# A change to a kernel

A Trainium2 kernel in raw Bass. Each change is traced through the code before it is run; then its result is given, and at the end why.

## The inputs

From the reference program:

~~~python
D_MODEL = 1024
BATCH = 1
SEQ = 512
DEPTH = 1
HEAD_DIM = 64
NSA_HEADS = 8
NSA_KV_GROUPS = 2
NSA_GROUP = NSA_HEADS // NSA_KV_GROUPS
NSA_WIDTH = NSA_HEADS * HEAD_DIM
NSA_KV_WIDTH = NSA_KV_GROUPS * HEAD_DIM
CMP_BLOCK = 32
CMP_STRIDE = 16
CMP_SPAN = CMP_BLOCK // CMP_STRIDE
CMP_HIDDEN = 256
SLC_BLOCK = 64
SLC_RATIO = SLC_BLOCK // CMP_STRIDE
SLC_TOPK = 16
OVERLAP_W = (1, 2, 2, 2, 1)
WINDOW = 512
WIN_QBLOCK = 128
REL_BUCKETS = 32
REL_MAX_DIST = 128
RWKV_HEADS = 8
RWKV_WIDTH = RWKV_HEADS * HEAD_DIM
LORA_W = 64
LORA_A = 64
LORA_G = 128
GN_EPS = 64e-5
D_FF = 2816
CONV_WIDTH = 3
RMS_EPS = 1e-6
NEG_INF = -1e30
FORCE = 1e9
RWKV_SIZES = (RWKV_WIDTH, RWKV_WIDTH, RWKV_WIDTH, LORA_W, LORA_A, LORA_G)
RWKV_IN_WIDTH = sum(RWKV_SIZES)
RWKV_SPLITS = tuple(np.cumsum(RWKV_SIZES)[:-1].tolist())
IN_WIDTH = sum(IN_SIZES)
IN_SPLITS = tuple(np.cumsum(IN_SIZES)[:-1].tolist())
A_HEADS = 8
A_HEAD_DIM = 64
A_WIDTH = A_HEADS * A_HEAD_DIM
IDX_HEADS = 8
B_HEADS = 4
def setup_inputs(seed=0):
    out = dict(first_inputs(seed))
    for name, value in second_inputs(seed + 1).items():
        if name != "x":
            out[name + "_2"] = value
    return out
def setup_inputs(seed=0):
    import zlib
    import numpy as np
    out = dict(_drawn_inputs(seed))
    spreads = {}
    factors = {'q_norm_g': 2.877,
     'cmp_pe_k': 3.638,
     'rwkv_w2': 3.032,
     'rwkv_ln_b': 5.189,
     'norm1_g_2': 3.024,
     'q_norm_g_2': 8.0,
     'k_norm_g_2': 8.0,
     'gla_out_norm_g_2': 6.266,
     'norm2_g_2': 3.37,
     'b_router_group_2': 8.0,
     'b_router_expert_2': 12.098}
    for name, (base, spread) in spreads.items():
        noise = np.random.default_rng([zlib.crc32(name.encode()), seed]).standard_normal(out[name].shape)
        drawn = base * np.exp(spread * noise) if base else spread * noise
        out[name] = jnp.asarray(drawn.astype(out[name].dtype))
    for name, factor in factors.items():
        out[name] = (out[name] * factor).astype(out[name].dtype)
    return out
~~~

## The kernel

This version passes the check below. Parts that the changes do not touch are left out, as marked.

~~~python
import math
from contextlib import ExitStack
import numpy as np
import concourse.bass as bass
from concourse import mybir
F32 = mybir.dt.float32
F32R = mybir.dt.float32r
BF16 = mybir.dt.bfloat16
I32 = mybir.dt.int32
U32 = mybir.dt.uint32
ALU = mybir.AluOpType
ACT = mybir.ActivationFunctionType
AX = mybir.AxisListType.X
P = 128
S, D = 512, 1024
TT = S // P
KD = D // P
NEG = -1e30
TAKEN = -3e38
RMS_EPS = 1e-6
DH, NH, NG, NR = 64, 8, 2, 4
KVW = NG * DH
CB, CS, CHID = 32, 16, 256
NC = S // CS - CB // CS + 1
# ... lines 25 to 34 left out
FT = DFF // P
# ... lines 36 to 49 left out
XG, XE, NE, DE = 4, 8, 32, 256
HB = 64
# ... lines 52 to 58 stand in the diff
    return np.where(n < 16, n, np.minimum(large, 31))
def level_mask(m):
# ... lines 61 to 86 left out
    where, at = {}, 0
# ... lines 88 to 99 left out
    def then_inc(self, sem, n):
        return self
SILENT = Silent()
class Engine:
    def __init__(self, e=None):
        self.e, self.seen = e, {}
    def wait_ge(self, *tokens):
        for t in tokens:
            if t is None:
                continue
            if isinstance(t, list):
                self.wait_ge(*t)
                continue
            sem, value = t
            if self.seen.get(sem.name, 0) < value:
                self.seen[sem.name] = value
                if self.e is not None:
                    self.e.wait_ge(sem, value)
    def matmul(self, out, lhsT, rhs, start=True, stop=True, skip_group_check=False):
        return SILENT
    def transpose(self, out, in_, ident):
        return SILENT
    def activation(self, out, in_, func, **kw):
        return SILENT
    def tensor_tensor(self, out, x, y, op):
        return SILENT
    def tensor_scalar(self, out, x, s1, op0, s2=None, op1=None):
        if self.e is None:
            return SILENT
        if op1 is None:
            return self.e.tensor_scalar(out, x, s1, None, op0)
        return self.e.tensor_scalar(out, x, s1, s2, op0, op1)
    def scalar_tensor_tensor(self, out, x, s, y, op0, op1):
        return SILENT
# ... lines 134 to 139 left out
    def tensor_copy(self, out, x):
        return SILENT
    def tensor_reduce(self, out, x, op):
        return SILENT if self.e is None else self.e.tensor_reduce(out, x, AX, op)
    def reciprocal(self, out, x):
        return SILENT if self.e is None else self.e.reciprocal(out, x)
    def memset(self, out, value):
        return SILENT
# ... lines 148 to 156 left out
        return SILENT if self.e is None else self.e.dma_start(out, in_, allow_slow_non_contiguous=slow)
    def dma_start_where(self, cond, out, in_):
        return SILENT if self.e is None else self.e.dma_start(out, in_, cond=cond)
# ... lines 160 to 166 left out
        return 0 if self.e is None else self.e.value_load(ap, min_val=least, max_val=most)
# ... lines 168 to 186 left out
        self.jobs = []
# ... lines 188 to 198 left out
    for _ in steps:
        pass
class Sems:
    def __init__(self, K, name):
        self.pe, self.act, self.dve, self.pool = (
            K.sem(f"{name}_{what}") for what in ("sums", "scalar", "vector", "gpsimd"))
class Box:
    pass
class Plan:
    def __init__(self, nc, ctx, w, where):
        self.nc, self.ctx, self.w, self.where = nc, ctx, w, where
        self.names, self.events, self.free, self.place = {}, {}, {}, {}
        self.prior, self.total, self.rings, self.counting = {}, {}, {}, True
# ... lines 212 to 219 left out
    def sb(self, ctx, name, shape, dt=F32):
        return ctx.enter_context(self.nc.sbuf_tensor(self.fresh(name), shape, dt))
    def sbs(self, ctx, name, n, shape, dt=F32):
        return [self.sb(ctx, f"{name}{i}", shape, dt) for i in range(n)]
    def c(self, name):
        lo, hi = self.where[name]
        return self.consts[:, lo:hi]
    def done(self, sem, *key, frees=(), step=1):
        n = self.count[sem.name] = self.count.get(sem.name, 0) + step
        if self.counting:
            assert key not in self.events, key
            self.events[key] = (sem, n)
            for k in frees:
                self.free.setdefault(k, []).append((sem, n))
            self.total[sem.name] = (sem, n)
        else:
            assert self.events[key] == (sem, n), key
        return sem, step
# ... lines 238 to 242 left out
    def at(self, *key):
        return self.events.get(key) if self.counting else self.events[key]
# ... lines 245 to 248 left out
    def end(self, *stages):
        return [self.total.get(s.name) for S in stages for s in (S.pe, S.act, S.dve, S.pool)]
    def take(self, ring, *key):
        slots = self.rings[ring]
        n = self.turns.get(ring, 0)
        self.turns[ring] = n + 1
        t = slots[n % len(slots)]
        before = self.holder.get(t.name)
        self.holder[t.name] = key
        self.place[key], self.prior[key] = t, before
        return t, self.freed(before)
def spread(ap, m, axis=2):
    shape = list(ap.shape)
    return ap.unsqueeze(axis).broadcast_to(shape[:axis] + [m] + shape[axis:])
def reversed_(ap):
    (pstep, p), (step, n) = ap.ap
    return bass.AP(tensor=ap.tensor, offset=ap.offset + step * (n - 1), ap=[[pstep, p], [-step, n]])
def tiles(ap, n=TT):
    return ap.rearrange("p (n t) -> p n t", n=n)
def sums(pe, out, lhs, rhs, n):
    for k in range(n):
        i = pe.matmul(out, lhs(k), rhs(k), start=(k == 0), stop=(k == n - 1))
    return i
# ... lines 272 to 283 left out
def norm_square(act, K, N, t):
    done, at = K.done, K.at
    ss, rc, rs = (N.st[:, 4 * t + j:4 * t + j + 1] for j in (0, 2, 3))
# ... lines 287 to 291 left out
    for half in range(2):
# ... lines 293 to 298 left out
def norm_row(dve, K, N, t):
    done, at = K.done, K.at
    ss, ms, rc, rs = (N.st[:, 4 * t + j:4 * t + j + 1] for j in range(4))
# ... lines 302 to 306 left out
    dve.scalar_tensor_tensor(N.rows[t][:, :], K.x[:, t, :], rs, N.gain[:, :], ALU.mult, ALU.mult).then_inc(*done(N.S.dve, N.name, "row", t))
def norm_out(dve, K, N, t):
    for half in range(2):
        at_ = (slice(None), slice(half * 4, half * 4 + 4), slice(t * P, (t + 1) * P))
# ... lines 311 to 318 left out
    for half in range(2):
        b, before = K.take("banks", N.name, t, half)
# ... lines 321 to 329 left out
def head_slots(tmp, n):
    return [tmp[(3 * n + j) % len(tmp)] for j in range(3)]
# ... lines 332 to 339 left out
def head_raw_vector(dve, K, H, n, width=S):
    dve.wait_ge(K.at(H.name, "head", n), head_slot_free(K, H, n, 0))
    dve.tensor_copy(head_slots(H.tmp, n)[0][:, 0:width], head_bank(K, H, n)[:, 0:width]).then_inc(
        *K.done(H.S.dve, H.name, "head raw", n, frees=[(H.name, "head", n)]))
def head_square_scalar(act, K, H, n, width=S):
# ... lines 345 to 352 stand in the diff
def head_scale_scalar(act, K, H, n, width=S):
    e = head_slots(H.tmp, n)[2]
    b = K.place.get((H.name, "sum", n), K.banks[0])
    act.wait_ge(K.at(H.name, "squares summed", n), head_slot_free(K, H, n, 2))
    act.activation(e[:, 0:width], b[:, 0:width], ACT.Ln, scale=1.0 / DH, bias=K.c("eps")).then_inc(
        *K.done(H.S.act, H.name, "log", n, frees=[(H.name, "sum", n)]))
    act.wait_ge(K.at(H.name, "log", n))
    act.activation(e[:, 0:width], e[:, 0:width], ACT.Exp, scale=-0.5).then_inc(*K.done(H.S.act, H.name, "scale", n))
def head_norm_vector(dve, K, H, n, out, gain, width=S):
    raw, _, e = head_slots(H.tmp, n)
    dve.wait_ge(K.at(H.name, "scale", n))
    dve.scalar_tensor_tensor(out, raw[:, 0:width], gain, e[:, 0:width], ALU.mult, ALU.mult).then_inc(
        *K.done(H.S.dve, H.name, "normed", n))
# ... lines 366 to 369 left out
    for j, (lo, hi) in enumerate(((0, 512), (512, 640))):
        b, before = K.take("banks", H.name, "bias", j)
# ... lines 372 to 374 left out
    for j, (lo, hi) in enumerate(((0, 512), (512, 640))):
# ... lines 376 to 389 left out
def attention_tensor(pe, K, A, side):
    done, at = K.done, K.at
    units = attention_units(A)
    def scores(m):
        two = []
        for n in (2 * m, 2 * m + 1):
# ... lines 396 to 402 stand in the diff
            if not masked:
                last.then_inc(*done(A.S.pe, A.name, "score", n))
        for n, B, i, h, out, w, masked in two:
            if masked:
                pe.wait_ge(B.mask_ready(i))
                pe.matmul(out, B.eye, B.mask(i), start=False, stop=True).then_inc(*done(A.S.pe, A.name, "score", n))
    def turn(n):
        br, i, h = units[n]
        b, before = K.take(A.turn_banks, A.name, "turn", n)
        pe.wait_ge(at(A.name, "prob", n), before)
# ... lines 413 to 415 left out
    def combine(n):
        br, i, h = units[n]
        if n % (4 * len(A.head_pairs)) in (0, 2):
            A.sum_bank[br, i] = K.take(A.value_banks, A.name, "values", br, i)
        b, before = A.sum_bank[br, i]
# ... lines 421 to 436 left out
def attention_scalar(act, K, A, side):
    done, at = K.done, K.at
    units = attention_units(A)
    for m in range(len(units) // 2 + 3):
        for n in (2 * m, 2 * m + 1):
            if n < len(units):
                br, i, h = units[n]
# ... lines 444 to 456 left out
def attention_vector(dve, K, A, side):
    done, at = K.done, K.at
    units = attention_units(A)
    for m in range(len(units) // 2 + 3):
        for n in (2 * m, 2 * m + 1):
            if n < len(units):
                br, i, h = units[n]
# ... lines 464 to 478 left out
        if 0 <= n < len(units) and last_of_rows(A, n):
            br, i, _ = units[n]
# ... lines 481 to 487 left out
        b, before = K.take("banks", name, "out", f)
# ... lines 489 to 498 left out
def nsa_memory(K, outer):
    M = Box()
    M.S, M.name = Sems(K, "nsa"), "nsa"
    M.small, M.relb_in, M.dist_in, M.shift, M.bias_out, M.bias_in = (
        K.sem(f"nsa_{n}_in") for n in ("small", "relb", "dist", "shift", "bias_store", "bias"))
    M.qT = K.sb(outer, "qT", [P, NR, S])
    M.ksT, M.kwT = K.sb(outer, "ksT", [P, S]), K.sb(outer, "kwT", [P, S])
    M.vs, M.vw = K.sb(outer, "vs", [P, TT, KVW]), K.sb(outer, "vw", [P, TT, KVW])
    M.x2 = K.oaT[:, :, :].rearrange("p (j g) t -> p j g t", j=2)
    M.gate = K.sb(outer, "nsa_gate", [P, TT, 3 * NH])
    M.big = K.sb(outer, "nsa_bias", [P, NH, 512])
# ... lines 510 to 532 stand in the diff
    M.cf = [K.sb(outer, f"coef{j}", [P, TT, 2, NH]) for j in range(2)]
    A.sc, A.pr, A.pt = (K.sbs(outer, f"nsa_{x}", n, [P, S]) for x, n in (("s", 4), ("p", 5), ("t", 4)))
    A.st = K.sb(outer, "nsa_stat", [P, 2, TT, 2, NH])
    A.big, A.sum_bank, A.fill = M.big, {}, 2
    A.score_banks, A.turn_banks, A.value_banks = "three score banks", "inner turn banks", "inner value banks"
    A.bias_ready = lambda: K.end(M.S)
    A.head_pairs = [(r, NR + r) for r in range(NR)]
    A.branches = []
    for j, (kT, vv) in enumerate(((M.ksT, M.vs), (M.kwT, M.vw))):
        B = Box()
        B.q = lambda h: M.qT[(h // NR) * DH:(h // NR + 1) * DH, h % NR, :]
# ... lines 544 to 550 stand in the diff
        cf, s = M.cf[br], M.att_o[(br * TT + (3, 0, 2, 1).index(i)) % 2]
        dve.reciprocal(cf[:, i, 0, :], sums_).then_inc(*done(A.S.dve, "nsa", "over", br, i))
        dve.wait_ge(at("nsa", "over", br, i))
        dve.tensor_tensor(cf[:, i, 1, :], cf[:, i, 0, :], M.gate[:, i, 1 + br:3 * NH:3], ALU.mult).then_inc(
            *done(A.S.dve, "nsa", "weight", br, i))
# ... lines 556 to 565 stand in the diff
    def project(key, v, col, *after):
        b, before = K.take("banks", *key)
        pe.wait_ge(before, *after)
        sums(pe, b[:, :], lambda k: v[:, k, col:col + P], lambda k: hT[:, k, :], KD).then_inc(*done(S_.pe, *key))
    def values(name, v, col, n):
        b, before = K.take("banks", "nsa", name)
# ... lines 572 to 588 left out
    b, before = K.take("banks", "nsa", "gate rows")
# ... lines 590 to 592 left out
    b, before = K.take("banks", "nsa", "gate")
    pe.wait_ge(before, at("nsa", "gate rows out"))
    for t in range(TT):
        i = pe.transpose(b[:, t * 24:(t + 1) * 24], M.gate_rows[:, t * P:(t + 1) * P], K.c("ident")[0:24, 0:24])
    i.then_inc(*done(S_.pe, "nsa", "gate"))
    bias_tensor(pe, K, M)
    b, before = K.take("banks", "nsa", "pe")
    pe.wait_ge(before, at("nsa", "small"))
    for j in range(2):
# ... lines 602 to 614 stand in the diff
        b, before = K.take("banks", "nsa", "head", 2 + r)
        pe.wait_ge(before)
        sums(pe, b[:, :], lambda k: v[:, k, r, :, :].rearrange("p g d -> p (g d)"), lambda k: hT[:, k, :], KD).then_inc(
# ... lines 618 to 668 stand in the diff
    M, done, at = K.nsa, K.done, K.at
    S_ = M.S
    def bank(*key):
        return K.place.get(key, K.banks[0])
    n = 0
    for half in range(2):
        for j, name in enumerate(("q_norm_g", "k_norm_g")):
            act.dma_start(M.gains[half * DH:(half + 1) * DH, j:j + 1], K.w[name].rearrange("o d -> d o"), slow=True).then_inc(
                *K.landed(M.small, "nsa", "gain", half, j))
        act.dma_start(M.w2k[:, :, half, :], rows_of(K.w["cmp_w2_k"])).then_inc(*K.landed(M.small, "nsa", "w2k", half))
# ... lines 679 to 682 left out
    def copied(out, key, src, func=ACT.Copy):
# ... lines 684 to 689 left out
    copied(M.vs[:, :, :], ("nsa", "vs"), tiles(bank("nsa", "vs")[:, :]))
    head_square_scalar(act, K, M, 1)
    head_scale_scalar(act, K, M, 1)
    copied(M.vw[:, :, :], ("nsa", "vw"), tiles(bank("nsa", "vw")[:, :]))
    act.wait_ge(at("nsa", "gate rows"))
    act.activation(M.gate_rows[:, :], bank("nsa", "gate rows")[0:24, :], ACT.Copy).then_inc(
        *done(S_.act, "nsa", "gate rows out", frees=[("nsa", "gate rows")]))
    copied(M.gate[:, :, :], ("nsa", "gate"), tiles(bank("nsa", "gate")[:, 0:96]), ACT.Sigmoid)
    act.wait_ge(at("nsa", "inner"))
    act.activation(M.hid[:, 1, :], M.hid[:, 2, :], ACT.Tanh, scale=math.sqrt(2 / math.pi)).then_inc(*done(S_.act, "nsa", "tanh"))
    for r in range(NR):
# ... lines 701 to 716 stand in the diff
    M, done, at = K.nsa, K.done, K.at
    S_ = M.S
    def bank(*key):
        return K.place.get(key, K.banks[0])
    dve.wait_ge(at("nsa", "small"))
    dve.tensor_scalar(M.gains[:, 0:1], M.gains[:, 0:1], DH ** -0.5, ALU.mult).then_inc(*done(S_.dve, "nsa", "gains"))
    dve.wait_ge(at("nsa", "gains"))
    gq, gk = M.gains[:, 0:1], M.gains[:, 1:2]
# ... lines 725 to 730 left out
    dve.tensor_copy(M.peT[:, :, :], bank("nsa", "pe")[:, 0:32].rearrange("p (j m) -> p j m", j=2)).then_inc(
        *done(S_.dve, "nsa", "peT", frees=[("nsa", "pe")]))
    dve.wait_ge(at("nsa", "peT"), at("nsa", "shifted"))
    for j in range(2):
        for g in range(NG):
# ... lines 736 to 746 stand in the diff
    dve.tensor_tensor(x3, x3, x, ALU.mult).then_inc(*done(S_.dve, "nsa", "x3"))
    dve.wait_ge(at("nsa", "x3"))
    dve.scalar_tensor_tensor(inner, x3, 0.044715, x, ALU.mult, ALU.add).then_inc(*done(S_.dve, "nsa", "inner"))
    dve.wait_ge(at("nsa", "tanh"))
    dve.scalar_tensor_tensor(act_, x3, 1.0, x, ALU.add, ALU.mult).then_inc(*done(S_.dve, "nsa", "twice"))
# ... lines 752 to 826 stand in the diff
        t, before = K.take("weights", *key)
        sp.wait_ge(before)
        for n, (out, src) in enumerate(parts(t)):
# ... lines 830 to 848 left out
    M = Box()
    M.S = Sems(K, "rwkv")
    M.rows_in = K.sem("rwkv_rows_in")
    M.mu, M.vec = K.sb(ctx, "mu", [P, 14]), K.sb(ctx, "rwkv_vec", [P, 8, 4])
    K.mixed = K.sb(ctx, "rw_mixed", [P, 14, S])
    M.rows = K.mixed[0:46, 13, 0:P]
    M.lor, M.xg = K.mixed[:, 0, :], K.mixed[:, 1, :]
    M.RKV = [[K.mixed[:, 2 + 3 * f + j, :] for j in range(3)] for f in range(4)]
    K.rings["rw banks"], K.rings["side banks"] = K.banks[0:6], K.banks[6:8]
    x = K.x[:, :, :].rearrange("p t d -> p (t d)")
    K.p1 = [x[:, j * (S + 1):(j + 1) * (S + 1)] for j in range(3)]
    M.mix_tmp = [x[:, 3 * (S + 1) + j * S:3 * (S + 1) + (j + 1) * S] for j in range(2)]
    M.small = K.sem("rwkv_small_in")
    M.w2a2, M.g2 = K.sb(ctx, "w2a2", [P, RW]), K.sb(ctx, "g2", [P, RW])
    K.rwkv = M
    return M
RC, RN = 64, S // 64
# ... lines 866 to 873 left out
def rwkv_memory(K, ctx, M):
    M.thw = M.lor[0:DH, :]
    M.two = []
    for pp in range(2):
        B, room = Box(), K.sb(ctx, "rw_room", [P, 6176])
        B.room = room
        B.sw, B.L = (room[:, q * 1040:(q + 1) * 1040].rearrange("p (i n t) -> p i n t", i=2, n=RN) for q in range(2))
        B.aT, B.kk, B.t1, B.t2 = (room[:, 2080 + q * 1024:3104 + q * 1024].rearrange("p (i t) -> p i t", i=2) for q in range(4))
        B.rT, B.kT, B.vT = (K.mixed[:, 2 + 6 * pp + j:6 + 6 * pp + j:3, :] for j in range(3))
        M.two.append(B)
    first, second = (B.room for B in M.two)
    M.Y = [in_chunks(first[:, u * S:(u + 1) * S]) for u in range(4)]
    M.rhs, M.sa, M.Z = ([first[:, 4128 + (2 * q + r) * 256:4384 + (2 * q + r) * 256] for r in range(2)] for q in range(3))
    M.Zs = first[:, 5664:5920]
    M.square, M.affine = second[:, 0:1024], second[:, 1024:2048].rearrange("p (f t) -> p f t", f=4)
    M.yst = second[:, 2048:2176].rearrange("p (q j g) -> p q j g", q=2, j=4)
    M.Kt, M.Bt = ([K.sb(ctx, f"rw_{n}", [P, RN, RC])[:, :, :] for _ in range(4)] for n in ("Kt", "Bt"))
    rooms = [(K.sb(ctx, f"rw_{n}", [P, 2 * S])[:, :], first[:, lo:lo + 2 * S]) for n, lo in (("U", 2080), ("W", 3104))]
    M.U, M.W = ([in_chunks(t[:, i * S:(i + 1) * S]) for t in two for i in range(2)] for two in rooms)
    M.y = [t.rearrange("p (n u d) -> p n u d", n=4, u=4) for t in rooms[0]]
    M.low = [in_chunks(K.mixed[:, 3 + 3 * u, :]) for u in range(4)]
    lent = K.rings["weights"][1][:, :], K.x[:, :, :].rearrange("p t d -> p (t d)")
    M.AK, M.AB, M.Vt = ([t[:, lo + i * n:lo + (i + 1) * n] for t in lent for i in range(2)]
                        for lo, n in ((0, 1024), (2048, 512), (3072, 512)))
    M.AK, M.AB, M.Vt = [in_chunks(t, 2 * RC) for t in M.AK], [in_chunks(t) for t in M.AB], [in_chunks(t) for t in M.Vt]
    M.AM_rooms = [t[:, 0:3072] for t in lent]
    M.ra = K.rings["weights"][2][:, :].rearrange("p (f n x t) -> p f n x t", f=4, n=RN, x=2)
    M.zs = K.sb(ctx, "rw_zs", [P, RN, 2, 2])
    M.ones = second[:, 5152:5152 + RN * (RC + 1)]
# ... lines 903 to 907 left out
    t, before = K.take("weights", "weights", "lora")
# ... lines 909 to 911 left out
        t, before = K.take("weights", "weights", "pair", f)
        sp.wait_ge(before)
        v = weight_view(t, 384)
        for j, col in enumerate((COL_R, COL_K, COL_V)):
# ... lines 916 to 921 left out
def rwkv_project_tensor(pe, K, which, ring="one side bank"):
    M, done, at, hT = K.rwkv, K.done, K.at, K.hT
    if 0 in which:
        b, before = K.take(ring, "rw vec")
# ... lines 926 to 928 left out
    for q in which:
        f, j = divmod(q - 2, 3)
        key = ("weights", "lora") if q < 2 else ("weights", "pair", f)
        v, col = (weight_view(K.place[key], 256), q * P) if q < 2 else (weight_view(K.place[key], 384), j * P)
        b, before = K.take(ring, "rw mixed", q)
# ... lines 934 to 940 left out
def rwkv_project_scalar(act, K, which):
    M, done, at = K.rwkv, K.done, K.at
    if 0 in which:
        yield
    for q in which:
        for _ in range(KD // 2):
            yield
        act.wait_ge(at("rw mixed", q), at("rw mix", q - 3) if q >= 3 else at("rw p1 zero"))
        act.activation(K.p1[q % 3][:, 1:S + 1], K.place.get(("rw mixed", q), K.banks[0])[:, :], ACT.Copy).then_inc(
            *done(M.S.act, "rw raw", q, frees=[("rw mixed", q)]))
def rwkv_project_vector(dve, K, which):
    M, done, at = K.rwkv, K.done, K.at
# ... lines 953 to 961 left out
        col = 12 + q if q < 2 else 4 * j + f
        d = M.mix_tmp[q % 2]
        for _ in range(KD // 2):
# ... lines 965 to 975 left out
    M = K.rwkv
    for n, src in enumerate(("rwkv_mu", "rwkv_w0", "rwkv_a0", "rwkv_k_k", "rwkv_k_a", "rwkv_r_k", "rwkv_ln_g", "rwkv_ln_b")):
# ... lines 978 to 1168 left out
    def bank(*key):
        return K.place.get(key, K.banks[0])
# ... lines 1171 to 1267 left out
    def bank(*key):
        return K.place.get(key, K.banks[0])
# ... lines 1270 to 1767 left out
def ffn_scalar(act, K):
    M, at, done = K.ffn, K.at, K.done
    ffn_cuts(cut_scalar, act, K, 1)
    for f in range(FT):
# ... lines 1772 to 1777 left out
        for two in range(2):
            col, u, c = two * FT + f, M.ub[(3 * f + two) % 4], M.cb[(2 * f + two) % 4]
# ... lines 1780 to 1801 left out
def ffn_vector(dve, K):
# ... lines 1803 to 1809 left out
    for f in range(FT):
# ... lines 1811 to 1816 left out
        for two in range(2):
            col, u, c = two * FT + f, M.ub[(3 * f + two) % 4], M.cb[(2 * f + two) % 4]
# ... lines 1819 to 1841 left out
def dsa_memory(K, outer):
# ... lines 1843 to 1871 left out
    A.score_banks, A.turn_banks, A.value_banks = "four score banks", "two turn banks", "value banks"
    A.bias_ready = lambda: K.at("dsa", "bias skewed")
    B = Box()
    B.q = lambda h: M.qT[(h % 2) * DH:(h % 2 + 1) * DH, h // 2, :]
# ... lines 1876 to 1882 stand in the diff
    def finish(dve, br, i, b, sums_, bank):
        dve.reciprocal(M.rc[:, i, :], sums_).then_inc(*K.done(A.S.dve, "dsa", "over", i))
        dve.wait_ge(K.at("dsa", "over", i))
        dve.tensor_tensor(K.obT[:, i, :].rearrange("p (h d) -> p h d", h=NH), b[:, :].rearrange("p (h d) -> p h d", h=NH),
                          spread(M.rc[:, i, :], DH), ALU.mult).then_inc(*K.done(A.S.dve, "dsa", "o", i, frees=[bank]))
# ... lines 1888 to 1971 left out
    def bank(*key):
        return K.place.get(key, K.banks[0])
# ... lines 1974 to 2013 left out
    def bank(*key):
        return K.place.get(key, K.banks[0])
# ... lines 2016 to 2206 left out
    def bank(*key):
        return K.place.get(key, K.banks[0])
# ... lines 2209 to 2260 left out
    def bank(*key):
        return K.place.get(key, K.banks[0])
# ... lines 2263 to 2410 left out
        def sb(name, shape, dt=F32):
            return K.sb(c, name, shape, dt)
# ... lines 2413 to 2595 left out
    def bank(*key):
        return K.place.get(key, K.banks[0])
# ... lines 2598 to 2621 left out
    def over(n):
        act.wait_ge(at("moe", "up done", n - 3) if n > 2 else [at("moe", "h stored", t) for t in range(TT)], at("moe", "tile experts"), at("moe", "over cleared"))
        experts = [over_expert(act, K, n, side) for side in range(2)]
        for q in range(4):
            for side, (at_, used) in enumerate(experts):
                for two, name in enumerate(("w_exp_gate_2", "w_exp_up_2")):
                    act.dma_start_where(used, M.over[side, q][:, two, :, :], up_rows(K, at_, name, q, 4)).then_inc(
                        *K.landed(M.over_in[side, q], "weights", "over", n, side, q, *(("gate",) if two == 0 else ())))
# ... lines 2630 to 2644 left out
    def bank(*key):
        return K.place.get(key, K.banks[0])
# ... lines 2647 to 2871 left out
def tensor_program(pe, K):
    first_block(K)
    for t in range(TT):
# ... lines 2875 to 2881 stand in the diff
    second_block(K)
    dsa_tensor(pe, K)
# ... lines 2884 to 2888 left out
def scalar_program(act, K):
    first_block(K)
    load_gain(act, K, K.n1)
    for t in range(TT):
# ... lines 2893 to 2899 stand in the diff
    ffn_scalar(act, K)
# ... lines 2901 to 2909 left out
def vector_program(dve, K):
# ... lines 2911 to 2914 left out
            norm_out(dve, K, K.n1, t - 1)
# ... lines 2916 to 2922 stand in the diff
    ffn_vector(dve, K)
# ... lines 2924 to 2932 left out
def gpsimd_program(pool, K):
    first_block(K)
    pool.wait_ge(K.end(K.n1.S))
# ... lines 2936 to 2942 stand in the diff
    second_block(K)
# ... lines 2944 to 2994 left out
~~~

## The check

Each version is built for the chip and then run in the instruction-level simulator with its race detector on. The run must end, and the outputs must be finite and agree with the reference within bounds. A version can fail by a data race, a semaphore race, a deadlock, NaN or inf, wrong values, a read of memory that it has not written, or a refusal by the build. The simulator fills memory that was never written with NaN and refuses most reads of bytes that still belong to an earlier tile.

## Change 1, to the kernel above

~~~diff
--- before.py
+++ after.py
@@ -52,7 +52,7 @@
 NHALF = 2 * S // HB + NE
 NOVER = NHALF - NE
 NPAIR, NBASE = NHALF // 2, NE // 2
-NB = NG * NC
+NB = 32
 def t5_bucket(n):
     large = 16 + (np.log(np.maximum(n, 1).astype(np.float32) / np.float32(16)) / np.float32(math.log(8))
                   * np.float32(16)).astype(np.int32)
@@ -345,8 +345,8 @@
     raw, sq, _ = head_slots(H.tmp, n)
     act.wait_ge(K.at(H.name, "head raw", n), head_slot_free(K, H, n, 1))
     act.activation(sq[:, 0:width], raw[:, 0:width], ACT.Square).then_inc(*K.done(H.S.act, H.name, "square", n))
-def head_sum_tensor(pe, K, H, n, width=S):
-    b, before = K.take("banks", H.name, "sum", n)
+def head_sum_tensor(pe, K, H, n, width=S, ring="banks"):
+    b, before = K.take(ring, H.name, "sum", n)
     pe.wait_ge(K.at(H.name, "square", n), before)
     pe.matmul(b[:, 0:width], K.c("ones64"), head_slots(H.tmp, n)[1][:, 0:width]).then_inc(
         *K.done(H.S.pe, H.name, "squares summed", n))
@@ -396,7 +396,7 @@
             br, i, h = units[n]
             B, w = A.branches[br], (i + 1) * P
             b, before = K.take(A.score_banks, A.name, "score", n)
-            pe.wait_ge(before, B.ready())
+            pe.wait_ge(before, B.ready(h))
             two.append((n, B, i, h, b[:, 0:w], w, B.mask is not None and i > 0))
         for n, B, i, h, out, w, masked in two:
             last = pe.matmul(out, B.q(h)[:, i * P:(i + 1) * P], B.k(h)[:, 0:w], start=True, stop=not masked)
@@ -510,23 +510,21 @@
     M.relb = K.sb(outer, "nsa_relb", [33, NH])
     M.o = K.obT
     M.rel_bias = K.w["rel_bias"]
+    M.C = compressed_memory(K, outer)
     M.bias_dram = K.nc.dram_tensor("nsa_dram", (NH, 640), F32, kind="Internal").ap()
     with ExitStack() as ctx:
         M.tmp = [K.mixed[:, n, :] for n in range(6)]
         M.raw = K.mixed[:, 6:8, :]
-        M.gains = K.sb(ctx, "nsa_gains", [P, 2])
+        M.gains = K.sb(outer, "nsa_gains", [P, 2])
+        M.C.gain = M.gains[:, 1:2]
         M.pe_in, M.peT = K.sb(ctx, "pe_in", [16, 2, P]), K.sb(ctx, "peT", [P, 2, 16])
         M.w2k, M.w2v = K.sb(ctx, "w2k", [P, 2, 2, DH]), K.sb(ctx, "w2v", [P, 2, DH])
         M.dist = K.sb(ctx, "dist", list(K.dist_dram.shape))
         M.gate_rows = K.mixed[0:24, 8, :]
         M.bias_row = K.sb(ctx, "nsa_row", [NH, 640])
-        M.win = K.sb(ctx, "cmp_win", [P, 2, NG, NC, CB // 2])
-        M.hid = K.mixed[0:NB, 9:13, :]
-        M.actT = K.sb(ctx, "cmp_actT", [P, 4, NB])
-        M.kcT, M.vc = K.sb(ctx, "kcT", [P, NB]), K.sb(ctx, "vc", [P, NG, DH])
-        M.bias_c = K.sb(ctx, "bias_c", [P, TT, NH, 32])
-        M.pc, M.pcT = K.sbs(ctx, "cmp_p", TT, [P, NH, 32]), K.sbs(ctx, "cmp_pT", TT, [P, 2, P])
-        M.st, M.coef = K.sb(ctx, "cmp_stat", [P, TT, 3, NH]), K.sb(ctx, "cmp_coef", [P, TT, NH])
+        M.win = K.sb(ctx, "cmp_win", [P, 2, NG, NB, CB // 2])
+        M.hid = K.mixed[:, 9:11, :].rearrange("p q (i n) -> p (q i) n", i=2)
+        M.actT = K.sb(ctx, "cmp_actT", [P, 2, 2, NG * NB])
     A = M.A = Box()
     A.name, A.S = "nsa attention", Sems(K, "nsa_attention")
     M.att_o = K.sbs(outer, "att_o", 2, [P, NW])
@@ -544,7 +542,7 @@
         B.k = lambda h, kT=kT: kT[(h // NR) * DH:(h // NR + 1) * DH, :]
         B.v = lambda h, j2, vv=vv: vv[:, j2, (h // NR) * DH:(h // NR + 1) * DH]
         B.mask = None
-        B.ready = lambda: K.end(M.S)
+        B.ready = lambda h: [K.at("nsa", "normed", 2 + h % NR), K.at("nsa", "vs", "out"), K.at("nsa", "vw", "out")]
         A.branches.append(B)
     def finish(dve, br, i, b, sums_, bank):
         done, at = K.done, K.at
@@ -556,10 +554,135 @@
         dve.wait_ge(at("nsa", "weight", br, i))
         dve.tensor_tensor(s[:, :].rearrange("p (h d) -> p h d", h=NH), b[:, :].rearrange("p (h d) -> p h d", h=NH),
                           spread(cf[:, i, 1, :], DH), ALU.mult).then_inc(*done(A.S.dve, "nsa", "weighted", br, i, frees=[bank]))
-        dve.wait_ge(at("nsa", "weighted", br, i))
+        dve.wait_ge(at("nsa", "weighted", br, i), at("compressed", "o", i))
         dve.tensor_tensor(M.o[:, i, :], M.o[:, i, :], s[:, :], ALU.add).then_inc(*done(A.S.dve, "nsa", "o", br, i))
     A.finish = finish
     return M
+ROW_ORDER = 3, 0, 2, 1
+def compressed_memory(K, ctx):
+    C = Box()
+    C.S, C.name = Sems(K, "compressed"), "compressed"
+    C.tmp = K.sbs(ctx, "cmp_tmp", 3, [P, DH])
+    C.key, C.v = K.sb(ctx, "cmp_key", [P, NG * NB]), K.sb(ctx, "cmp_v", [P, 4 * DH])
+    C.bias = K.sb(ctx, "cmp_bias", [P, TT, NH * NB])
+    C.p = [K.mixed[:, 11 + half, :] for half in range(2)]
+    x = K.x[:, :, :].rearrange("p t d -> p (t d)")
+    C.pT = [x[:, 2816 + half * S:2816 + (half + 1) * S] for half in range(2)]
+    C.st = K.sb(ctx, "cmp_stat", [P, 2, 3, 2 * NH])
+    C.gate = K.sb(ctx, "cmp_gate", [P, TT, NH])
+    return C
+def compressed_tensor(pe, K):
+    M, C, done, at, ring = K.nsa, K.nsa.C, K.done, K.at, "one side bank"
+    head_sum_tensor(pe, K, C, 0, DH, ring)
+    yield
+    yield
+    for half in range(2):
+        b, before = K.take(ring, "compressed", "score", half)
+        pe.wait_ge(before, at("compressed", "key", 1))
+        for j in range(2):
+            i = ROW_ORDER[2 * half + j]
+            for r in range(NR):
+                m = pe.matmul(b[:, (j * NR + r) * DH:(j * NR + r + 1) * DH], M.qT[:, r, i * P:(i + 1) * P], C.key[:, :])
+        m.then_inc(*done(C.S.pe, "compressed", "score", half))
+        yield
+        yield
+    for half in range(2):
+        b, before = K.take(ring, "compressed", "turn", half)
+        pe.wait_ge(before, at("compressed", "prob", half))
+        for q in range(4):
+            m = pe.transpose(b[:, q * P:(q + 1) * P], C.p[half][:, q * P:(q + 1) * P], K.c("ident"))
+        m.then_inc(*done(C.S.pe, "compressed", "turned", half))
+        yield
+        yield
+    for n, i in enumerate(ROW_ORDER):
+        b, before = K.take(ring, "compressed", "value", i)
+        pe.wait_ge(before, at("compressed", "copied", n // 2), at("compressed", "v", 3))
+        for q in range(2):
+            lo = (n % 2 * 2 + q) * P
+            m = pe.matmul(b[:, q * 256:(q + 1) * 256], C.pT[n // 2][:, lo:lo + P], C.v[:, :])
+        m.then_inc(*done(C.S.pe, "compressed", "value", i))
+        yield
+        yield
+def compressed_scalar(act, K):
+    C, done, at = K.nsa.C, K.done, K.at
+    head_scale_scalar(act, K, C, 0, DH)
+    yield
+    yield
+    for half in range(2):
+        act.wait_ge(at("compressed", "less", half))
+        act.activation(C.p[half], C.p[half], ACT.Exp).then_inc(*done(C.S.act, "compressed", "prob", half))
+        yield
+        yield
+    for half in range(2):
+        act.wait_ge(at("compressed", "turned", half))
+        act.activation(C.pT[half], K.place.get(("compressed", "turn", half), K.banks[0])[:, :], ACT.Copy).then_inc(
+            *done(C.S.act, "compressed", "copied", half, frees=[("compressed", "turn", half)]))
+        yield
+        yield
+    for i in ROW_ORDER:
+        yield
+        yield
+def compressed_vector(dve, K):
+    M, C, done, at = K.nsa, K.nsa.C, K.done, K.at
+    def heads(ap):
+        return ap.rearrange("p (q n) -> p q n", n=NB)
+    def over(half):
+        sm_, rc = C.st[:, half, 1, :], C.st[:, half, 2, :]
+        dve.wait_ge(at("compressed", "prob", half))
+        dve.tensor_reduce(sm_, heads(C.p[half]), ALU.add).then_inc(*done(C.S.dve, "compressed", "sum", half))
+        dve.wait_ge(at("compressed", "sum", half))
+        dve.tensor_scalar(sm_, sm_, 1e-30, ALU.max).then_inc(*done(C.S.dve, "compressed", "floor", half))
+        dve.wait_ge(at("compressed", "floor", half))
+        dve.reciprocal(rc, sm_).then_inc(*done(C.S.dve, "compressed", "over", half))
+        dve.wait_ge(at("compressed", "over", half), at("compressed", "gate", TT - 1))
+        dve.tensor_tensor(rc, rc, C.gate[:, 2 * half:2 * half + 2, :].rearrange("p j h -> p (j h)"), ALU.mult).then_inc(
+            *done(C.S.dve, "compressed", "coef", half))
+    raw, _, e = head_slots(C.tmp, 0)
+    dve.wait_ge(at("compressed", "scale", 0), at("compressed", "key zero"))
+    for g in range(NG):
+        rows, cols = slice(g * DH, (g + 1) * DH), slice(g * NB, (g + 1) * NB)
+        dve.scalar_tensor_tensor(C.key[rows, cols], raw[rows, cols], C.gain[rows, :], e[rows, cols], ALU.mult, ALU.mult).then_inc(
+            *done(C.S.dve, "compressed", "key", g))
+    yield
+    dve.wait_ge(at("compressed", "bias set"), at("nsa", "bias skewed"), at("nsa", "gate", "out"))
+    for n, i in enumerate(ROW_ORDER):
+        col = P * i + P - CB
+        m = min(NC, col // CS + 1)
+        (pstep, p_), (hstep, h_), _ = M.big[:, :, :].ap
+        first = M.big[:, :, col:col + 1]
+        src = bass.AP(tensor=first.tensor, offset=first.offset, ap=[[pstep, p_], [hstep, NR], [NR * hstep, NG], [-CS, m]])
+        dve.tensor_copy(C.bias[:, n, :].rearrange("p (r g n) -> p r g n", r=NR, g=NG)[:, :, :, 0:m], src).then_inc(
+            *done(C.S.dve, "compressed", "bias", n))
+        dve.tensor_scalar(C.gate[:, n, :].rearrange("p (r g) -> p r g", r=NR),
+                          M.gate[:, i, 0:3 * NH:3].rearrange("p (g r) -> p r g", g=NG), K.c("valid_c")[:, i:i + 1], ALU.mult).then_inc(
+            *done(C.S.dve, "compressed", "gate", n))
+    yield
+    for half in range(2):
+        if half:
+            over(0)
+        s, mx = C.p[half], C.st[:, half, 0, :]
+        dve.wait_ge(at("compressed", "score", half), at("compressed", "bias", 2 * half + 1))
+        dve.tensor_tensor(s, K.place.get(("compressed", "score", half), K.banks[0])[:, :],
+                          C.bias[:, 2 * half:2 * half + 2, :].rearrange("p j c -> p (j c)"), ALU.add).then_inc(
+            *done(C.S.dve, "compressed", "biased", half, frees=[("compressed", "score", half)]))
+        dve.wait_ge(at("compressed", "biased", half))
+        dve.tensor_reduce(mx, heads(s), ALU.max).then_inc(*done(C.S.dve, "compressed", "max", half))
+        dve.wait_ge(at("compressed", "max", half))
+        dve.tensor_tensor(heads(s), heads(s), spread(mx, NB), ALU.subtract).then_inc(*done(C.S.dve, "compressed", "less", half))
+        yield
+        yield
+    over(1)
+    for half in range(2):
+        yield
+        yield
+    for n, i in enumerate(ROW_ORDER):
+        dve.wait_ge(at("compressed", "value", i), at("compressed", "coef", n // 2))
+        dve.tensor_tensor(M.o[:, i, :].rearrange("p (g r d) -> p r g d", g=NG, r=NR),
+                          K.place.get(("compressed", "value", i), K.banks[0])[:, :].rearrange("p (r g d) -> p r g d", r=NR, g=NG),
+                          spread(C.st[:, n // 2, 2, n % 2 * NH:(n % 2 + 1) * NH].rearrange("p (r g) -> p r g", r=NR), DH, 3),
+                          ALU.mult).then_inc(*done(C.S.dve, "compressed", "o", i, frees=[("compressed", "value", i)]))
+        yield
+        yield
 def nsa_tensor(pe, K):
     M, hT, done, at = K.nsa, K.hT, K.done, K.at
     S_ = M.S
@@ -602,13 +725,13 @@
         i = pe.transpose(b[:, j * 16:(j + 1) * 16], M.pe_in[:, j, :], K.c("ident")[0:16, 0:16])
     i.then_inc(*done(S_.pe, "nsa", "pe"))
     b, before = K.take("banks", "nsa", "hidden")
-    pe.wait_ge(before)
-    for j in range(2):
-        v1 = K.place["weights", "nsa w1", j][:, :].rearrange("p (m n) -> p m n", m=16)
-        wj = M.win[:, j, :, :, :].rearrange("p g n m -> p (g n) m")
-        pe.wait_ge(at("weights", "nsa w1", j), at("nsa", "window", j, 1))
-        sums(pe, b[0:NB, j * 256:(j + 1) * 256], lambda k: wj[:, :, k], lambda k: v1[:, k, :], CB // 2).then_inc(
-            *done(S_.pe, "nsa", "hidden", j, frees=[("weights", "nsa w1", j)]))
+    v1 = [K.place["weights", "nsa w1", j][:, :].rearrange("p (m n) -> p m n", m=16) for j in range(2)]
+    wj = [M.win[:, j, :, :, :].rearrange("p g n m -> p (g n) m") for j in range(2)]
+    pe.wait_ge(before, at("nsa", "window pad"), [at("weights", "nsa w1", j) for j in range(2)], at("nsa", "window", 1, NG - 1))
+    for k in range(CB // 2):
+        for j in range(2):
+            i = pe.matmul(b[j * DH:(j + 1) * DH, 0:CHID], wj[j][:, :, k], v1[j][:, k, :], start=(k == 0), stop=(k == CB // 2 - 1))
+    i.then_inc(*done(S_.pe, "nsa", "hidden", frees=[("weights", "nsa w1", j) for j in range(2)]))
     v = K.place["weights", "nsa q"][:, :].rearrange("p (k r g d) -> p k r g d", k=KD, r=NR, g=NG)
     pe.wait_ge(at("weights", "nsa q"))
     for r in range(NR):
@@ -618,51 +741,25 @@
             *done(S_.pe, "nsa", "head", 2 + r, frees=[("weights", "nsa q")] if r == NR - 1 else []))
         if r:
             head_sum_tensor(pe, K, M, 1 + r)
-    b, before = K.take("banks", "nsa", "act")
-    pe.wait_ge(before, at("nsa", "hid"))
-    for u in range(4):
-        i = pe.transpose(b[:, u * NB:(u + 1) * NB], M.hid[:, 3, u * P:(u + 1) * P], K.c("ident")[0:NB, 0:NB])
-    i.then_inc(*done(S_.pe, "nsa", "act"))
-    b, before = K.take("banks", "nsa", "head", 6)
+        if r == NR - 2:
+            b, before = K.take("banks", "nsa", "act")
+            pe.wait_ge(before, at("nsa", "hid"))
+            for u in range(2):
+                i = pe.transpose(b[:, u * P:(u + 1) * P], M.hid[:, 3, u * P:(u + 1) * P], K.c("ident"))
+            i.then_inc(*done(S_.pe, "nsa", "act"))
+    b, before = K.take("banks", "compressed", "head", 0)
     pe.wait_ge(before, at("nsa", "actT"))
-    sums(pe, b[:, 0:NB], lambda k: M.w2k[:, k, :, :], lambda k: M.actT[:, k, :], 2).then_inc(*done(S_.pe, "nsa", "head", 6))
-    head_sum_tensor(pe, K, M, 5)
+    sums(pe, b[:, 0:DH], lambda k: M.w2k[:, k, :, :], lambda k: M.actT[:, k, 0, :], 2).then_inc(*done(S_.pe, "compressed", "head", 0))
     b, before = K.take("banks", "nsa", "vc")
     pe.wait_ge(before)
-    for r in range(NR):
-        for g in range(NG):
-            i = sums(pe, b[32 * r:32 * r + NC, g * DH:(g + 1) * DH], lambda k: M.actT[:, 2 + k, g * NC:(g + 1) * NC],
-                     lambda k: M.w2v[:, k, :], 2)
-            if r == 0 and g == 0:
-                i.then_inc(*done(S_.pe, "nsa", "vc first"))
-                head_sum_tensor(pe, K, M, 6, NB)
+    for j in range(4):
+        g = j % NG
+        i = sums(pe, b[NB * j:NB * (j + 1), j * DH:(j + 1) * DH], lambda k: M.actT[:, k, 1, g * NB:(g + 1) * NB],
+                 lambda k: M.w2v[:, k, :], 2)
     i.then_inc(*done(S_.pe, "nsa", "vc"))
-    for i in range(TT):
-        for g in range(NG):
-            b, before = K.take("banks", "nsa", "cmp score", i, g)
-            half = slice(g * DH, (g + 1) * DH)
-            pe.wait_ge(before, at("nsa", "normed", 5), at("nsa", "normed", 6))
-            for r in range(NR):
-                m = pe.matmul(b[:, r * 32:r * 32 + NC], M.qT[half, r, i * P:(i + 1) * P], M.kcT[half, g * NC:(g + 1) * NC])
-            m.then_inc(*done(S_.pe, "nsa", "cmp score", i, g))
-    for i in range(TT):
-        b, before = K.take("banks", "nsa", "cmp turn", i)
-        pe.wait_ge(before, at("nsa", "cmp prob", i))
-        for g in range(NG):
-            m = pe.transpose(b[:, g * P:(g + 1) * P], M.pc[i][:, g * NR:(g + 1) * NR, :].rearrange("p h n -> p (h n)"), K.c("ident"))
-        m.then_inc(*done(S_.pe, "nsa", "cmp turned", i))
-    for i in range(TT):
-        pe.wait_ge(at("nsa", "cmp copied", i), at("nsa", "vc out", NR - 1))
-        for r in range(NR):
-            b, before = K.take("banks", "nsa", "cmp value", i, r)
-            rows = slice(32 * r, 32 * r + NC)
-            pe.wait_ge(before)
-            for g in range(NG):
-                m = pe.matmul(b[:, g * DH:(g + 1) * DH], M.pcT[i][rows, g, :], M.vc[rows, g, :])
-            m.then_inc(*done(S_.pe, "nsa", "cmp value", i, r))
-    pe.wait_ge(K.end(M.S))
+    head_sum_tensor(pe, K, M, 5)
     side = Side()
-    side.jobs.append(rwkv_project_tensor(pe, K, range(11)))
+    side.jobs += [compressed_tensor(pe, K), rwkv_project_tensor(pe, K, range(11))]
     attention_tensor(pe, K, M.A, side)
     turn_tensor(pe, K, M.A.S, "oa", M.o, lambda t: at("nsa", "o", 1, t))
 def nsa_scalar(act, K):
@@ -701,16 +798,12 @@
         if r:
             head_scale_scalar(act, K, M, 1 + r)
         head_square_scalar(act, K, M, 2 + r)
+    head_square_scalar(act, K, M.C, 0, DH)
     head_scale_scalar(act, K, M, 5)
-    head_square_scalar(act, K, M, 6, NB)
-    head_scale_scalar(act, K, M, 6, NB)
-    for i in range(TT):
-        act.wait_ge(at("nsa", "cmp less", i))
-        act.activation(M.pc[i][:, :, :], M.pc[i][:, :, :], ACT.Exp).then_inc(*done(S_.act, "nsa", "cmp prob", i))
     act.wait_ge(K.end(M.S))
     rwkv_rows_scalar(act, K)
     side = Side()
-    side.jobs.append(rwkv_project_scalar(act, K, range(11)))
+    side.jobs += [compressed_scalar(act, K), rwkv_project_scalar(act, K, range(11))]
     attention_scalar(act, K, M.A, side)
     turn_scalar(act, K, M.A.S, "oa", K.oaT)
 def nsa_vector(dve, K):
@@ -736,11 +829,11 @@
             row = M.x2[:, j, g, :]
             (pstep, p_), _ = row.ap
             windows = bass.AP(tensor=row.tensor, offset=row.offset, ap=[[pstep, p_], [CS, NC], [2, CB // 2]])
-            dve.tensor_tensor(M.win[:, j, g, :, :], windows, spread(M.peT[:, j, :], NC, 1), ALU.add).then_inc(
+            dve.tensor_tensor(M.win[:, j, g, 0:NC, :], windows, spread(M.peT[:, j, :], NC, 1), ALU.add).then_inc(
                 *done(S_.dve, "nsa", "window", j, g))
     x, x3, inner, act_ = (M.hid[:, i, :] for i in range(4))
-    dve.wait_ge(at("nsa", "hidden", 1))
-    dve.tensor_copy(x, bank("nsa", "hidden")[0:NB, :]).then_inc(*done(S_.dve, "nsa", "x", frees=[("nsa", "hidden")]))
+    dve.wait_ge(at("nsa", "hidden"))
+    dve.tensor_copy(x, bank("nsa", "hidden")[:, 0:CHID]).then_inc(*done(S_.dve, "nsa", "x", frees=[("nsa", "hidden")]))
     dve.wait_ge(at("nsa", "x"))
     dve.tensor_tensor(x3, x, x, ALU.mult).then_inc(*done(S_.dve, "nsa", "x2"))
     dve.wait_ge(at("nsa", "x2"))
@@ -752,75 +845,36 @@
     dve.wait_ge(at("nsa", "twice"))
     dve.tensor_scalar(act_, act_, 0.5, ALU.mult).then_inc(*done(S_.dve, "nsa", "hid"))
     for r in range(NR):
+        if r == NR - 1:
+            dve.wait_ge(at("nsa", "act"))
+            dve.tensor_copy(M.actT[:, :, :, :], bank("nsa", "act")[:, 0:2 * P].rearrange("p (u j n) -> p u j n", u=2, j=2)).then_inc(
+                *done(S_.dve, "nsa", "actT", frees=[("nsa", "act")]))
         if r:
             head_norm_vector(dve, K, M, 1 + r, M.qT[:, r - 1, :], gq)
         head_raw_vector(dve, K, M, 2 + r)
-    dve.wait_ge(at("nsa", "act"))
-    dve.tensor_copy(M.actT[:, :, :], bank("nsa", "act")[:, 0:4 * NB].rearrange("p (u n) -> p u n", u=4)).then_inc(
-        *done(S_.dve, "nsa", "actT", frees=[("nsa", "act")]))
+    head_raw_vector(dve, K, M.C, 0, DH)
     head_norm_vector(dve, K, M, 5, M.qT[:, 3, :], gq)
-    head_raw_vector(dve, K, M, 6, NB)
-    head_norm_vector(dve, K, M, 6, M.kcT[:, :], gk, NB)
-    dve.wait_ge(at("nsa", "vc"), at("nsa", "vc zero"))
-    for r in range(NR):
-        dve.tensor_copy(M.vc[32 * r:32 * r + NC, :, :],
-                        bank("nsa", "vc")[32 * r:32 * r + NC, 0:P].rearrange("p (g d) -> p g d", g=NG)).then_inc(
-            *done(S_.dve, "nsa", "vc out", r, frees=[("nsa", "vc")] if r == NR - 1 else []))
-    dve.wait_ge(at("nsa", "bias_c zero"), at("nsa", "bias skewed"))
-    for i in range(TT):
-        col = P * i + P - CB
-        n = min(NC, col // CS + 1)
-        (pstep, p_), (hstep, h_), _ = M.big[:, :, :].ap
-        first = M.big[:, :, col:col + 1]
-        src = bass.AP(tensor=first.tensor, offset=first.offset, ap=[[pstep, p_], [hstep, h_], [-CS, n]])
-        dve.tensor_copy(M.bias_c[:, i, :, 0:n], src).then_inc(*done(S_.dve, "nsa", "bias_c", i))
-    dve.wait_ge(at("nsa", "bias_c", TT - 1))
-    for i in range(TT):
-        s = M.pc[i]
-        dve.tensor_copy(s[:, :, NC:32], M.bias_c[:, i, :, NC:32]).then_inc(*done(S_.dve, "nsa", "cmp rest", i))
-        for g in range(NG):
-            v3 = bank("nsa", "cmp score", i, g)[:, 0:P].rearrange("p (h n) -> p h n", h=NR)[:, :, 0:NC]
-            hs = slice(g * NR, (g + 1) * NR)
-            dve.wait_ge(at("nsa", "cmp score", i, g))
-            dve.tensor_tensor(s[:, hs, 0:NC], v3, M.bias_c[:, i, hs, 0:NC], ALU.add).then_inc(
-                *done(S_.dve, "nsa", "cmp biased", i, g, frees=[("nsa", "cmp score", i, g)]))
-        mx, sm_, rc = (M.st[:, i, j, :] for j in range(3))
-        dve.wait_ge(at("nsa", "cmp biased", i, NG - 1))
-        dve.tensor_reduce(mx, s[:, :, :], ALU.max).then_inc(*done(S_.dve, "nsa", "cmp max", i))
-        dve.wait_ge(at("nsa", "cmp max", i))
-        dve.tensor_tensor(s[:, :, :], s[:, :, :], spread(mx, 32), ALU.subtract).then_inc(*done(S_.dve, "nsa", "cmp less", i))
-        dve.wait_ge(at("nsa", "cmp prob", i))
-        dve.tensor_reduce(sm_, s[:, :, :], ALU.add).then_inc(*done(S_.dve, "nsa", "cmp sum", i))
-        dve.wait_ge(at("nsa", "cmp sum", i))
-        dve.tensor_scalar(sm_, sm_, 1e-30, ALU.max).then_inc(*done(S_.dve, "nsa", "cmp floor", i))
-        dve.wait_ge(at("nsa", "cmp floor", i))
-        dve.reciprocal(rc, sm_).then_inc(*done(S_.dve, "nsa", "cmp over", i))
-        dve.wait_ge(at("nsa", "cmp over", i), at("nsa", "gate", "out"))
-        dve.scalar_tensor_tensor(M.coef[:, i, :], rc, K.c("valid_c")[:, i:i + 1], M.gate[:, i, 0:3 * NH:3], ALU.mult, ALU.mult).then_inc(
-            *done(S_.dve, "nsa", "cmp coef", i))
-    for i in range(TT):
-        dve.wait_ge(at("nsa", "cmp turned", i))
-        dve.tensor_copy(M.pcT[i][:, :, :], bank("nsa", "cmp turn", i)[:, 0:2 * P].rearrange("p (g n) -> p g n", g=2)).then_inc(
-            *done(S_.dve, "nsa", "cmp copied", i, frees=[("nsa", "cmp turn", i)]))
-    for i in range(TT):
-        for r in range(NR):
-            dve.wait_ge(at("nsa", "cmp value", i, r), at("nsa", "cmp coef", i))
-            dve.tensor_tensor(M.o[:, i, :].rearrange("p (g r d) -> p g r d", g=NG, r=NR)[:, :, r, :],
-                              bank("nsa", "cmp value", i, r)[:, 0:P].rearrange("p (g d) -> p g d", g=NG),
-                              spread(M.coef[:, i, r:NH:NR], DH), ALU.mult).then_inc(
-                *done(S_.dve, "nsa", "cmp o", i, r, frees=[("nsa", "cmp value", i, r)]))
+    dve.wait_ge(at("nsa", "vc"), at("compressed", "v zero"))
+    for j in range(4):
+        at_ = (slice(NB * j, NB * (j + 1)), slice(j * DH, (j + 1) * DH))
+        dve.tensor_copy(M.C.v[at_], bank("nsa", "vc")[at_]).then_inc(
+            *done(S_.dve, "compressed", "v", j, frees=[("nsa", "vc")] if j == 3 else []))
     dve.wait_ge(K.end(M.S))
     side = Side()
-    side.jobs.append(rwkv_project_vector(dve, K, range(11)))
+    side.jobs += [compressed_vector(dve, K), rwkv_project_vector(dve, K, range(11))]
     attention_vector(dve, K, M.A, side)
 def nsa_gpsimd(pool, K):
     M, done, at = K.nsa, K.done, K.at
     pool.memset(M.relb[32:33, :], 1.0).then_inc(*done(M.S.pool, "nsa", "relb one"))
+    pool.wait_ge(at("nsa", "relb one"))
+    pool.memset(M.win[:, :, :, NC:NB, :].rearrange("p j g n m -> p (j g) n m"), 0.0).then_inc(*done(M.S.pool, "nsa", "window pad"))
+    pool.wait_ge(at("nsa", "window pad"))
+    pool.memset(M.C.v[:, :], 0.0).then_inc(*done(M.S.pool, "compressed", "v zero"))
+    pool.wait_ge(at("compressed", "v zero"))
+    pool.memset(M.C.key[:, :], 0.0).then_inc(*done(M.S.pool, "compressed", "key zero"))
+    pool.wait_ge(at("compressed", "key zero"))
+    pool.memset(M.C.bias[:, :, :], NEG).then_inc(*done(M.S.pool, "compressed", "bias set"))
     bias_gpsimd(pool, K, M)
-    pool.wait_ge(at("nsa", "relb one"))
-    pool.memset(M.vc[:, :, :], 0.0).then_inc(*done(M.S.pool, "nsa", "vc zero"))
-    pool.wait_ge(at("nsa", "vc zero"))
-    pool.memset(M.bias_c[:, :, :, :], NEG).then_inc(*done(M.S.pool, "nsa", "bias_c zero"))
 def nsa_sync(sp, K):
     M, at = K.nsa, K.at
     def load(key, parts):
@@ -1876,7 +1930,7 @@
     B.k = lambda h: M.kT[(h % 2) * DH:(h % 2 + 1) * DH, h // 2, :]
     B.v = lambda h, j: M.va[:, j, h * DH:(h + 1) * DH]
     B.eye, B.mask = M.eye[:, :], lambda i: M.masks[:, i, 0:(i + 1) * P]
-    B.ready = lambda: K.end(M.S)
+    B.ready = lambda h: K.end(M.S)
     B.mask_ready = lambda i: K.at("dsa", "mask", i)
     A.branches = [B]
     A.head_pairs = [(h, h + 1) for h in range(0, NH, 2)]
@@ -2875,7 +2929,7 @@
         norm_turn(pe, K, K.n1, t)
     pe.wait_ge(K.end(K.n1.S))
     nsa_tensor(pe, K)
-    pe.wait_ge(K.end(K.nsa.S, K.nsa.A.S))
+    pe.wait_ge(K.end(K.nsa.S, K.nsa.C.S, K.nsa.A.S))
     rwkv_tensor(pe, K)
     merge_tensor(pe, K)
     ffn_tensor(pe, K)
@@ -2893,7 +2947,7 @@
         norm_square(act, K, K.n1, t)
     act.wait_ge(K.end(K.n1.S), K.at("consts"))
     nsa_scalar(act, K)
-    act.wait_ge(K.end(K.nsa.S, K.nsa.A.S))
+    act.wait_ge(K.end(K.nsa.S, K.nsa.C.S, K.nsa.A.S))
     rwkv_scalar(act, K)
     act.wait_ge(K.end(K.rwkv.S))
     merge_scalar(act, K)
@@ -2916,7 +2970,7 @@
     norm_out(dve, K, K.n1, TT - 1)
     dve.wait_ge(K.end(K.n1.S), K.at("consts"))
     nsa_vector(dve, K)
-    dve.wait_ge(K.end(K.nsa.S, K.nsa.A.S))
+    dve.wait_ge(K.end(K.nsa.S, K.nsa.C.S, K.nsa.A.S))
     rwkv_vector(dve, K)
     dve.wait_ge(K.end(K.rwkv.S))
     merge_vector(dve, K)
@@ -2936,7 +2990,7 @@
     nsa_gpsimd(pool, K)
     pool.wait_ge(K.end(K.nsa.S))
     rwkv_project_gpsimd(pool, K)
-    pool.wait_ge(K.end(K.nsa.A.S))
+    pool.wait_ge(K.end(K.nsa.C.S, K.nsa.A.S))
     rwkv_gpsimd(pool, K)
     pool.wait_ge(K.end(K.rwkv.S, K.merge.S, K.n2.S))
     ffn_gpsimd(pool, K)
~~~

### Trace

1. The diff in order.
   - `NB` goes from 62 to 32.
   - `head_sum_tensor` gains `ring`, and `B.ready` takes `h`.
   - `nsa_memory` adds `M.C` in `outer`, moves `gains` to `outer`, pads `win` to 32 blocks, puts `hid` on 128 rows of mixed rows 9 and 10, and reshapes `actT`.
   - The NSA `B.ready` becomes three events, and `finish` also waits on `("compressed", "o", i)`.
   - New `compressed_memory` allocates for `compressed_tensor`, `compressed_scalar` and `compressed_vector`, which run as side jobs on "one side bank".
   - `nsa_tensor` interleaves the hidden sums, moves the act transposes and makes a 4-quadrant `vc`. The old compressed branch is removed on three engines.
   - gpsimd gets the memsets for the window pad, `C.v`, `C.key` and `C.bias`.
   - The final waits add `K.nsa.C.S`.

2. Hidden sums. For k=0, 7 and 15, j=0 writes partitions 0-63 and j=1 writes 64-127 of columns 0:256, with start at k=0 only. Do the two open groups clear each other? The Trainium skill (PSUM) gives the zero region as the bank times the written quadrants. These groups use quadrants 0-1 and 2-3, so they stay apart. Each lhsT is `[128, 64]`, since NG*NB = 64. Block 31 of the window is written by the pad memset and awaited through `at("nsa", "window pad")`. The pad slice NC:NB is 31:32, disjoint from the DVE writes to 0:31.

3. `actT`. The rows of `hid` are j*64 + g*32 + n. Transposing two 128-column parts gives bank columns (u, j, n) with 2*2*64 = 256, and the copy uses that layout. The key sum reads `M.actT[:, k, 0, :]`, 64 columns. The `vc` sum reads j=1 and 32 columns at g*32. Both agree.

4. The order around the act transposes. PE waits on `hid` after sum 3. DVE emits `hid` before its head loop, and ACT emits tanh before its own. DVE at r=3 waits on `act`, which PE issues without needing raw 5. Then PE sum 4 needs square 4, which follows raw 4 at r=2. ACT's `square` for C needs raw C, while `scale` 5 needs PE sum 5, issued after `vc`. There is no cycle.

5. Key. `head_slots(C.tmp, 0)` gives slots 0, 1 and 2 of width 64. `w2k` holds both halves, so all 128 rows hold the key for all 64 columns. The product is stored only at rows g*64.. and columns g*32.., over zeros awaited through "key zero". A score matmul therefore gives 64 columns ordered (g, n). Padding column 31 comes from zero activations, and the logarithm has its eps bias, so it is finite.

6. Does C use memory that another job holds? `C.p` is mixed rows 11 and 12, while side projection covers q=0..10. `hid` in rows 9 and 10 ends before `K.end(M.S)`, awaited by DVE and ACT. `C.pT` takes x columns 2816..3839. `p1` ends at 1539 and `mix_tmp` at 2563, so these are apart. The `ctx` buffers may be reused by attention buffers. PE now starts scores earlier, but those write PSUM, and the DVE and ACT writers still wait on `K.end(M.S)`.

7. Early scores. `B.ready(h)` waits on `normed` 2 + h % 4. The keys' norms 0 and 1 were issued earlier on DVE and counted on the same semaphore, so their values are lower and covered. For the compressed scores, "key 1" is a C semaphore. DVE issued it after `K.end(M.S)`, which contains norm 5, so all of `qT` is ordered through it.

8. Bias and softmax. For n=0, i=3: col = 480 and m = 31. For n=1, i=0: col = 96 and m = 7. The source walks (r, g, n) with steps hstep, 4*hstep and -16, matching head g*4+r. The score bank is (j, r, g, n) = 2*4*2*32 = 512 columns. Reductions give 16 values per half. The gate is stored in the same (r, g) order. Removing the wait on "bias_c zero" is matched by "bias set".

9. Progress of the side jobs. Does `finish` wait on "compressed o" 3 before DVE has issued it? The vector generator has 1+1+4+4 = 10 yields before the first output. Row 3 closes around pair 7, and `A.fill = 2` suggests about 14 steps by then. `Side` and the deciding lines are left out, so no deadlock is shown.

10. Values. In a half, the columns of `C.p` are (j, r, g, n). Block `lo` for n%2 and q holds r = 2q and 2q+1, each with g = 0 and 1. `C.v` is block diagonal in j = 2r' + g, 64 output columns per block, with v of `g = j % NG`. So bank columns are q*256 + (2r'+g)*64 + d, which is exactly (r, g, d).

11. The final multiply. Its inputs are `.rearrange("p (r g d) -> p r g d", r=NR, g=NG)`, shape [128, 4, 2, 64], and the coefficients spread at axis 3, also [128, 4, 2, 64]. Its output is a view of `M.o[:, i, :]`, split with `g=NG` and `r=NR`. Is the output permuted to r, g anywhere? If not, and it splits without swapping:
    - Streamed position 0 is (r0, g0) and goes to head 0, which is right.
    - Position 1 is (r0, g1), head 4, but would land at output columns 64:128, head 1.
    - Position 2 is (r1, g0), head 1, and would land in head 2. Position 4, (r2, g0), head 2, would land in head 4.
    - Position 7 lands right.
    
    Six of eight heads get another head's compressed output. The removed code selected r explicitly on both sides, so it did not have this mix.

12. Does a consumer undo it? `finish` adds `s`, viewed as (h d) with h = g*4+r from `head_pairs` and `B.q`, straight onto `M.o`. Nothing swaps. The compressed contribution is gated by ordinary sigmoid values, so it is not negligible. All values stay finite.

13. Remaining places. The multiply has one PSUM input. `C.v` copies stay on quadrants 0, 32, 64 and 96. The final waits include `C.S`. The outer growth is about 6.5 KiB against removed inner tensors, and the total cannot be formed.

14. Weighing. If the output is not swapped, the output order in step 11 is certain on every schedule, while side pacing is only unshown. The element counts agree (512 each), so the fault is expected to appear as misplaced heads. Whether the builder demands equal shapes, the Trainium skill does not say. The forecast is finite wrong values.

Verdict before the run: it gives wrong values (chance of passing: 5 in 100).

### Result

The version failed with a data race.

~~~text
RaceCondition: Single-core race (core 0)
READ(nsa_bias) without proper synchronization with prior op WRITE(nsa_bias) that updates nsa_bias_in to 16, but this READ only waited on nsa_bias_in >= 0. The prior op is SDMA packets on SWDGE queue 0 (qPoolDynamic) engines 0,1,2,3,4,5,6,7,8,9,10,11,12,13,14,15 (#1 on engine 0).
Prior Instruction I-14296 :  PL DMACopy wait:S[nsa_bias_store_in]>=16 out=[dt.float32@nsa_bias_set:[[4096, 128], [512, 8], [1, 512]]] in=[dt.float32@nsa_dram_set:[[1, 128], [640, 8], [1, 512]]] queue=qPoolDynamic mode=Copy oob_is_err=True cce_op=AluOpType.bypass single_packet=False ant_dge_precooked=False  update:S[nsa_bias_in]+=16
Current Instruction I-8704 : DVE TENSOR_TENSOR_REDUCE_ADD_MIN wait:S[nsa_attention_sums]>=1 out=[dt.float32@nsa_s0_set:[[512, 128], [1, 512]], dt.float32@nsa_stat_set+48:[[128, 128], [1, 1]]] in=[dt.float32@bank0_set:[[512, 128], [1, 512]], dt.float32@nsa_bias_set+511:[[4096, 128], [-1, 512]], 300000000000000000000000000000000000000, -1] isa_opcode=174 verify=True op_name=TENSOR_TENSOR_REDUCE_ADD_MIN rd1_en=True subdim=0 shape=CustomDveShape.TTSS imm2=0.0 row=1 perf_max=0 stateful=False 
~~~

## Trying a fix

The message sets a `nsa_bias` read by the vector engine, whose own wait is `nsa_attention_sums` at least 1, against the gpsimd DMA that fills it and raises `nsa_bias_in` to 16; the read's view of that count is 0. `K.end(M.S)` collects only the four engine semaphores, and after the change none of them is raised behind a wait on this DMA, so it does not cover this DMA. Before the change, `nsa_vector` waited on `at("nsa", "bias skewed")` ahead of the old bias copies, hence ahead of attention. The change moved that wait behind a yield in `compressed_vector`, a side job that likely reaches it only after the first bias read. The wait can stand before `attention_vector`. `nsa_vector` is chosen because it holds whatever the left-out use of `A.bias_ready` is. The other printed reader of `M.big`, in `compressed_vector`, keeps its own wait.

~~~diff
--- before.py
+++ after.py
@@ -860,5 +860,5 @@
         dve.tensor_copy(M.C.v[at_], bank("nsa", "vc")[at_]).then_inc(
             *done(S_.dve, "compressed", "v", j, frees=[("nsa", "vc")] if j == 3 else []))
-    dve.wait_ge(K.end(M.S))
+    dve.wait_ge(K.end(M.S), at("nsa", "bias skewed"))
     side = Side()
     side.jobs += [compressed_vector(dve, K), rwkv_project_vector(dve, K, range(11))]
~~~

Every attention read of `nsa_bias` now follows the full count of 16 on `nsa_bias_in`. The DMA's chain starts in `bias_gpsimd` and needs nothing from the attention, so the wait closes no cycle, and no memory or count changes. Open risks that the race hid are the head order of the last multiply, which step 11 doubts, and the pacing of the side jobs against `finish`. They hold the chance well below certainty. Chance of passing: 62 in 100.

The patched version passed the check.

The run confirms that the added wait orders the DMA before the attention reads and closes no cycle (the patched version was not run on a chip). It cures the fault; whatever vector work the left-out body of `attention_vector` does before its first bias read now waits for the DMA too. The line that records "bias skewed" is left out, so that its token is `nsa_bias_in` at 16 is read from the message and the passing run. `A.bias_ready` is another place to mend. The forecast's "starts in `bias_gpsimd`" guesses at a left-out body, and `nsa_tensor` also calls `bias_tensor`. The pass does not settle the head order of step 11.

## Why change 1 failed

The deciding rule comes from the code, where `end` returns only the totals of `S.pe`, `S.act`, `S.dve` and `S.pool`, and from the Trainium skill (DMA): only the full completion increment shows that data has landed. Before the change, the wait that stood earlier in the vector engine's program order protected the attention too. A chip could read stale bias bytes, so the hazard is real there.

The trace in hindsight. Step 8 stopped short. It says "Removing the wait on "bias_c zero" is matched by "bias set"", which holds for that token, but the removed line held two tokens, and nothing in the step follows the second, `at("nsa", "bias skewed")`. Step 6 used `K.end(M.S)` only for buffer reuse, and no step asked whether it also covers the bias that attention reads. The separate `K.sem(f"nsa_{n}_in")` list and the unchanged `A.bias_ready` show the gap. No step visited `A.bias_ready`.

Step 14 called the swapped heads of step 11, if the output is not swapped, "certain on every schedule" and forecast wrong values. The patched version keeps that multiply and passed, so the run refutes the predicted failure. The printed output view is `"p (g r d) -> p r g d"`, which swaps g and r, so the order comes out right. Step 12's "not negligible" was never measured against those bounds, so it did not support the forecast.

Step 9's pacing question did not become a deadlock in the patched version, which keeps those waits.

To carry over. When a wait moves from an engine's main stream into an interleaved side job, list every later access that it protected, and check that something still orders each of them after the awaited event. A stand-in such as `K.end(M.S)` does so for a DMA if one of the counts it awaits is itself raised behind a wait on that DMA's semaphore, and not just because it awaits engine counts.
